# A change to a kernel

A Trainium2 kernel in Tile. Each change is traced through the code before it is run; then its result is given, and at the end why.

## The inputs

From the reference program:

~~~python
D_MODEL = 1024
BATCH = 1
SEQ = 512
DEPTH = 2
GRID_W = 64
CTX_LEN = 256
N_MOD = 9
D_FF = 2816
DEEPNORM_ALPHA = (2.0 * DEPTH) ** 0.25
DEEPNORM_BETA = (8.0 * DEPTH) ** -0.25
LN_EPS = 1e-6
GLA_HEADS = 4
GLA_DK = 32
GLA_DV = 64
GLA_GATE_RANK = 16
GLA_GATE_TAU = 16.0
GLA_CHUNK = 64
GLA_W = GLA_HEADS * GLA_DV
SWA_Q_HEADS = 8
SWA_KV_HEADS = 2
SWA_HEAD_DIM = 64
SWA_WINDOW = 128
SWA_BLOCK = 128
SWA_W = SWA_Q_HEADS * SWA_HEAD_DIM
ROPE_BASE = 10000.0
RWKV_HEADS = 4
RWKV_N = 64
RWKV_DECAY_RANK = 64
RWKV_A_RANK = 64
RWKV_GATE_RANK = 128
RWKV_GN_EPS = 64e-5
RWKV_W = RWKV_HEADS * RWKV_N
RWKV_SIZES = (RWKV_W, RWKV_W, RWKV_W, RWKV_DECAY_RANK, RWKV_DECAY_RANK,
              RWKV_A_RANK, RWKV_A_RANK, RWKV_GATE_RANK)
RWKV_IN = 3 * RWKV_W + 2 * RWKV_DECAY_RANK + 2 * RWKV_A_RANK + RWKV_GATE_RANK
D_IN = (2 * GLA_HEADS * GLA_DK + 2 * GLA_W + 2 * GLA_GATE_RANK
        + SWA_W + 2 * SWA_KV_HEADS * SWA_HEAD_DIM + RWKV_IN)
~~~

The reference program's inputs, by name, type and shape:

~~~text
x: float32 [1, 512, 1024]
c: float32 [1, 1024]
ctx: float32 [1, 256, 1024]
c_ctx: float32 [1024]
w_ada: float32 [2, 1024, 9216]
b_ada: float32 [2, 9216]
ffn1_wg: float32 [2, 1024, 2816]
ffn1_wu: float32 [2, 1024, 2816]
ffn1_wd: float32 [2, 2816, 1024]
ffn2_wg: float32 [2, 1024, 2816]
ffn2_wu: float32 [2, 1024, 2816]
ffn2_wd: float32 [2, 2816, 1024]
ln_g: float32 [2, 3, 1024]
ln_b: float32 [2, 3, 1024]
w_in: float32 [2, 1024, 2720]
w_out: float32 [2, 1024, 1024]
gla_gate_up: float32 [2, 2, 16, 128]
gla_gate_bias: float32 [2, 2, 128]
gla_norm_g: float32 [2, 256]
swa_sink: float32 [2, 8]
rwkv_mu: float32 [2, 1152]
rwkv_w0: float32 [2, 2, 256]
rwkv_w_up: float32 [2, 2, 64, 256]
rwkv_a0: float32 [2, 2, 256]
rwkv_a_up: float32 [2, 2, 64, 256]
rwkv_g_up: float32 [2, 128, 256]
rwkv_k_k: float32 [2, 256]
rwkv_k_a: float32 [2, 256]
rwkv_r_k: float32 [2, 4, 64]
rwkv_gn_g: float32 [2, 256]
rwkv_gn_b: float32 [2, 256]
~~~

## The kernel

This version passes the check below. Parts that the changes do not touch are left out, as marked.

~~~python
import math
from contextlib import ExitStack
import numpy as np
import concourse.bass as bass
import concourse.tile as tile
from concourse import mybir
F32 = mybir.dt.float32
BF16 = mybir.dt.bfloat16
F32R = mybir.dt.float32r
U32 = mybir.dt.uint32
AF = mybir.ActivationFunctionType
ALU = mybir.AluOpType
PSUM = bass.MemoryType.PSUM
DRAM = bass.MemoryType.DRAM
P = 128
D = 1024
KT = D // P
NX = 512
NC = 256
NT = NX + NC
DEPTH = 2
DFF = 2816
FT = DFF // P
GROUPS = (0, 4, 8, 12, 16, 19, 22)
GMAX = 5
NMOD = 9
ALPHA = (2.0 * DEPTH) ** 0.25
LN_EPS = 1e-6
GN_EPS = 64e-5
C0 = math.exp(-0.5)
TAU = 16.0
NEG = -1.0e30
V_BADA = 0
V_LNG = 72
V_LNB = 96
V_GB = 120
V_NG = 122
V_MU = 124
V_W0 = 133
V_A0 = 137
V_KK = 141
V_KA = 143
V_RK = 145
V_GG = 147
V_GNB = 149
V_SINK = 151
NV = 159
T_RW = 0
T_GQ = 9
T_GK = 10
T_GV = 11
T_GG = 13
T_SQ = 15
T_SK = 19
T_SV = 20
class Stream:
    def __init__(self, name, idx, n, side):
        self.name, self.idx, self.n, self.side = name, idx, n, side
        self.nb, self.nch, self.nseg = n // P, n // 32, n // 256
        self.alpha = None
X = Stream("x", 0, NX, "left")
C = Stream("c", 1, NC, "right")
def _consts():
# ... lines 64 to 104 left out
    c["i16"] = np.tile(np.eye(16, dtype=f)[None], (P, 1, 1))
# ... lines 106 to 143 left out
CONSTS = _consts()
class K:
    def __init__(self, ctx, tc, ins, out):
        self.ctx, self.tc, self.nc, self.ins, self.out = ctx, tc, tc.nc, ins, out
    def pool(self, es, name, side=None, bufs=1):
        return es.enter_context(self.tc.tile_pool(name=name, bufs=bufs, side=side))
    def setup(self):
        tc, nc, ctx = self.tc, self.nc, self.ctx
        self.cp = self.pool(ctx, "cp")
        self.wpool = {"m": (self.pool(ctx, "wm"), 2, 2)}
        self.stp = self.pool(ctx, "stp")
        self.open_psum(1, 3, 1)
        self.dp = ctx.enter_context(tc.tile_pool(name="dp", bufs=1, space=DRAM))
        X.up = self.pool(ctx, "upx")
        self.ces = ExitStack()
        C.up = self.pool(self.ces, "upc", "right")
        cc = self.cp.tile([P, KT, 2], F32, name="cc")
        nc.scalar.dma_start(cc, self.ins["cc"])
        self.sc = self.cp.tile([P, KT, 38], F32, name="sc")
        nc.vector.memset(self.sc, 0.0)
# ... lines 164 to 167 left out
        for l in range(DEPTH):
            v = self.cp.tile([P, NV], F32, name=f"vec{l}")
            nc.scalar.dma_start(v, self.ins["vec"][l])
            self.vec.append(v)
            self.ms.append([self.cp.tile([P, KT, 2], F32, name=f"ms{l}_{i}") for i in range(NMOD)])
            d = self.cp.tile([P, 34], F32, name=f"dv{l}")
# ... lines 174 to 179 left out
            nc.vector.tensor_scalar(d[:, 20:22], v[:, V_GB:V_GB + 2], -1.0, None, ALU.mult)
            self.dv.append(d)
        with ExitStack() as es:
            self.load_consts(self.pool(es, "tmp"), ("ones_s",))
            self.ones_r = self.cp.tile([P, P], F32R, name="ones_r")
            self.nc.scalar.activation(self.ones_r, self.c["ones_s"], AF.Copy)
        self.load_consts(self.cp, ("ident", "idp", "ones_m", "b64", "hm", "hs", "hq"))
        self.eps = self.cp.tile([P, 2], F32, name="eps")
        nc.vector.memset(self.eps[:, 0:1], LN_EPS)
        nc.vector.memset(self.eps[:, 1:2], GN_EPS)
        self.nsplit = 0
        self.nada, self.tail, self.pre = 8, None, {}
        self.wnames = []
        self.im1 = {s.name: [self.dp.tile([16, 4160], F32, name=f"im1{s.name}{i}") for i in range(2)] for s in (X, C)}
        self.im2 = {s.name: [self.dp.tile([16, 4160], F32, name=f"im2{s.name}{i}") for i in range(2)] for s in (X, C)}
        self.nbatch = 0
        self.rsd = [self.dp.tile([P, NX], F32, name=f"rsd{l}") for l in range(DEPTH)]
        self.spill = {(s.name, l): self.dp.tile([P, KT, s.n], F32, name=f"spill{s.name}{l}")
                      for s in (X, C) for l in range(DEPTH)}
    def load_consts(self, pool, names):
        for n in names:
            t = pool.tile(list(CONSTS[n].shape), F32, name=f"c_{n}")
            self.nc.scalar.dma_start(t, self.ins[f"c_{n}"])
            self.c[n] = t
    def open_psum(self, ln, mm, mi):
        self.pes = ExitStack()
        self.nbank = {"ln": ln, "mm": mm, "mi": mi}
        self.pm = self.psum_pool(self.pes, f"pm{mm}")
    def psum_pool(self, es, name):
        return es.enter_context(self.tc.tile_pool(name=name, bufs=1, space=PSUM))
    def pln(self, name):
        return self.pm.tile([P, 512], F32, name=name, tag="ln", bufs=self.nbank["ln"])
    def pmm(self, name):
        return self.pm.tile([P, 512], F32, name=name, tag="mm", bufs=self.nbank["mm"])
    def weights(self, es, s, raw, n):
        self.wpool["f"] = (self.pool(es, f"wf{s.name}{len(self.wnames)}", s.side), raw, n)
        self.wnames.append(0)
    def work_pool(self, es, s, name):
        pool = self.pool(es, name, s.side)
        self.load_consts(pool, ("eg",))
        s.eg = self.c["eg"]
        return pool
    def dump(self, name, t, n):
        pass
    def mark(self, name):
        pass
    def ada_chunk(self, l, ch):
# ... lines 227 to 231 left out
        ps = self.ada_ps
        for qt in range(4):
            w = self.wpool["f"][0].tile([P, 2, 256], F32, name=f"wa{l}_{ch}_{qt}", tag="wada", bufs=self.nada)
            nc.sync.dma_start(w, self.ins["ada"][l, ch, qt])
            for x in range(2):
                k = 2 * qt + x
                g = k % 4
                nc.tensor.matmul(ps[32 * g:32 * g + 32, :256], self.sc[:, k, 6 - 2 * cc:38 - 2 * cc], w[:, x, :],
                                 start=cc == 0 and k < 4, stop=cc == 3 and k >= 4)
        if cc < 3:
            return
        r = self.wpool["f"][0].tile([P, 2, 256], F32, name=f"adr{l}_{i}", tag="wada", bufs=self.nada)[:, 0]
        nc.vector.tensor_copy(r, ps[:, :256])
        def tail():
            for j in range(2):
                nc.tensor.matmul(ps[:, 256 + 8 * j:264 + 8 * j], r[:, j * P:(j + 1) * P], self.c["sel"],
                                 start=True, stop=True)
            b = self.vec[l][:, V_BADA + 8 * i:V_BADA + 8 * i + 8].rearrange("p (a j) -> p a j", j=2)
            nc.vector.tensor_tensor(self.ms[l][i].rearrange("p (a j) s -> p a j s", j=2),
                                    ps[:, 256:272].rearrange("p (j a s) -> p a j s", j=2, s=2),
                                    b.unsqueeze(3).to_broadcast([P, 4, 2, 2]), ALU.add)
        self.tail = tail
    def ada_tail(self):
        if self.tail is not None:
            t, self.tail = self.tail, None
            t()
    def ada_some(self, n):
        self.credit += n
        while self.credit >= 1 and self.pending:
            self.credit -= 1
            self.ada_chunk(*self.pending.pop(0))
    def ada_need(self, l, i):
        while any(x[0] < l or (x[0] == l and x[1] // 4 <= i) for x in self.pending):
            self.ada_chunk(*self.pending.pop(0))
        while self.pending and self.pending[0][1] % 4:
            self.ada_chunk(*self.pending.pop(0))
        self.ada_tail()
    def load_split(self, ap, k0, n, name, lane):
        nc = self.nc
        wp, nr, nw = self.wpool[lane]
        raw = wp.tile([P, 4, P], F32, name=f"r_{name}", tag="raw", bufs=nr)
        nc.sync.dma_start(raw[:, :n], ap[:, k0:k0 + n])
        hi = wp.tile([P, 4, P], F32R, name=f"h_{name}", tag="whi", bufs=nw)
        lo = wp.tile([P, 4, P], F32R, name=f"l_{name}", tag="wlo", bufs=nw)
        nc.scalar.activation(hi[:, :n], raw[:, :n], AF.Copy)
        self.nsplit += 1
        e = nc.vector if self.nsplit % 2 else nc.gpsimd
        e.tensor_tensor(lo[:, :n], raw[:, :n], hi[:, :n].bitcast(F32), ALU.subtract)
        return hi, lo
    def step(self, n):
        return 4 if n % 4 == 0 or n > 6 else (n + 1) // 2 if n > 4 else n
    def prefetch(self, ap, n, name, lane):
        step = self.step(n)
        for k0 in range(0, n, step):
            self.pre[name, k0] = self.load_split(ap, k0, min(step, n - k0), f"{name}_{k0}", lane)
    def products(self, outs, mh, ml, n, N, lane="f"):
        step = self.step(n)
        for k0 in range(0, n, step):
            w = min(step, n - k0)
            ws = [self.pre.pop((name, k0), None) or self.load_split(ap, k0, w, f"{name}_{k0}", lane) for _, ap, name in outs]
            for k in range(w):
                kk = k0 + k
                for (ps, _, _), (hi, lo) in zip(outs, ws):
                    for a, (wt, mv) in enumerate(((hi, mh), (lo, mh), (hi, ml))):
                        self.nc.tensor.matmul(ps[:, :N], wt[:, k, :], mv[kk][:, :N],
                                              start=kk == 0 and a == 0, stop=kk == n - 1 and a == 2)
    def product(self, ps, ap, mh, ml, n, N, name, lane="f"):
        nc = self.nc
        step = self.step(n)
        for k0 in range(0, n, step):
            w = min(step, n - k0)
            hi, lo = self.pre.pop((name, k0), None) or self.load_split(ap, k0, w, f"{name}_{k0}", lane)
            for k in range(w):
                for a, (wt, mv) in enumerate(((hi, mh), (hi, ml), (lo, mh))):
                    kk = k0 + k
                    nc.tensor.matmul(ps[:, :N], wt[:, k, :], mv[kk][:, :N],
                                     start=kk == 0 and a == 0, stop=kk == n - 1 and a == 2)
    def split(self, hi, lo, src):
        self.nc.scalar.activation(hi, src, AF.Copy)
        self.nc.gpsimd.tensor_tensor(lo, src, hi.bitcast(F32), ALU.subtract)
    def new_u(self, s, nm):
        s.uh = [s.up.tile([P, s.n], F32R, name=f"uh{s.name}{k}_{nm}", tag=f"uh{k}") for k in range(KT)]
        s.ul = [s.up.tile([P, s.n], F32R, name=f"ul{s.name}{k}_{nm}", tag=f"ul{k}") for k in range(KT)]
    def mod_vectors(self, s, l, i, ln):
        nc = self.nc
        nm = f"{s.name}{l}_{i}"
        sh, sc = self.ms[l][3 * i][:, :, s.idx], self.ms[l][3 * i + 1][:, :, s.idx]
        A = self.cp.tile([P, KT], F32, name=f"A{nm}", tag="mvA", bufs=3)
        B = self.cp.tile([P, KT], F32, name=f"B{nm}", tag="mvB", bufs=3)
# ... lines 321 to 331 left out
    def gate_vector(self, s, l, i):
        g = self.cp.tile([P, KT], F32, name=f"gt{s.name}{l}_{i}", tag="gt", bufs=3)
        self.nc.vector.tensor_scalar(g, self.ms[l][3 * i + 2][:, :, s.idx], 1.0 if i == 1 else 0.5, None, ALU.mult)
        return g
    def modulate(self, s, j, t, A, B, pool):
        nc = self.nc
        uf = pool.tile([P, s.n], F32, name="uf", tag="uf", bufs=2)
        nc.vector.tensor_scalar(uf, t, A[:, j:j + 1], B[:, j:j + 1], ALU.mult, ALU.add)
        self.split(s.uh[j], s.ul[j], uf)
    def ffn(self, s, l, f, pool, r, between=0, pmm=None, beside=False):
        nc = self.nc
        pmm = pmm or self.pmm
        i = 0 if f == 0 else 2
        n = s.n
        gt = None
        if f == 0 and l == 0:
            s.alpha = None
        self.mark(f"ffn{s.name}{l}{f}")
        H = {}
        def hidden(m):
            nm = f"{s.name}{l}{f}_{m}"
            if m == 0:
                pg, pu = pmm("pg" + nm), pmm("pu" + nm)
                self.products([(pg, self.ins["wg"][f, l, m], "g" + nm), (pu, self.ins["wu"][f, l, m], "u" + nm)],
                              s.uh, s.ul, KT, n)
            else:
                pg = pmm("pg" + nm)
                self.product(pg, self.ins["wg"][f, l, m], s.uh, s.ul, KT, n, "g" + nm)
                pu = pmm("pu" + nm)
                self.product(pu, self.ins["wu"][f, l, m], s.uh, s.ul, KT, n, "u" + nm)
            sg = pool.tile([P, n], F32, name="sg" + nm, tag="sg", bufs=2)
            if beside:
                nc.scalar.activation(sg, pg[:, :n], AF.Tanh, scale=0.5)
                nc.vector.scalar_tensor_tensor(sg, sg, 1.0, pg[:, :n], ALU.add, ALU.mult)
                nc.vector.scalar_tensor_tensor(sg, sg, 0.5, pu[:, :n], ALU.mult, ALU.mult)
            else:
                nc.scalar.activation(sg, pg[:, :n], AF.Silu)
                nc.vector.tensor_tensor(sg, sg, pu[:, :n], ALU.mult)
            h = pool.tile([P, n], F32R, name="hh" + nm, tag="hh", bufs=GMAX)
            hlo = pool.tile([P, n], F32R, name="hl" + nm, tag="hl", bufs=GMAX)
            self.split(h, hlo, sg)
            H[m] = h, hlo
            for j in range(2 * m, min(2 * m + 2, KT)):
                if s.alpha is not None:
                    s.alpha(j)
            self.ada_some(between)
        hidden(0)
        for gi, (k0, k1) in enumerate(zip(GROUPS[:-1], GROUPS[1:])):
            for m in range(k0 + 1, min(k1 + 1, FT)):
                hidden(m)
            if gt is None:
                self.ada_need(l, 3 * i + 2)
                gt = self.gate_vector(s, l, i)
            if k1 == FT:
                self.ada_need(l, 0)
            hh, hl = zip(*(H.pop(m) for m in range(k0, k1)))
            for j in range(KT):
                py = pmm(f"py{s.name}{l}{f}_{gi}_{j}")
                self.product(py, self.ins["wd"][f, l, j, :, k0:k1], hh, hl, k1 - k0, n, f"d{s.name}{l}{f}_{gi}_{j}")
                nc.vector.scalar_tensor_tensor(r[j], py[:, :n], gt[:, j:j + 1], r[j], ALU.mult, ALU.add)
                if gi == len(GROUPS) - 3:
# ... lines 393 to 395 left out
    def ln_shift(self, s, j, r, pool):
        nc = self.nc
        n = s.n
        if j == 0:
            s.shift = pool.tile([P, n], F32, name="shift", tag="shift")
            ps = self.pln("shift")
            h = pool.tile([P, n], F32R, name="shr", tag="uf", bufs=2)
            nc.scalar.activation(h, r[0], AF.Copy)
            nc.tensor.matmul(ps[:, :n], self.ones_r, h, start=True, stop=True)
            nc.scalar.activation(s.shift, ps[:, :n], AF.Copy)
        nc.gpsimd.tensor_tensor(r[j], r[j], s.shift, ALU.subtract)
    def ln_stat(self, s, j, r, pool):
        nc = self.nc
        n = s.n
        if j == 0:
            s.acc1 = pool.tile([P, n], F32, name="acc1", tag="sg", bufs=2)
            s.acc2 = pool.tile([P, n], F32, name="acc2", tag="sg", bufs=2)
# ... lines 413 to 415 left out
        s.sq = pool.tile([P, n], F32, name="sq", tag="uf", bufs=2)
# ... lines 417 to 421 left out
        if j == KT - 4:
            t = self.cp.tile([P, 1], F32, name="sqt", tag="sqt")
            nc.scalar.activation(t, s.acc2[:, 0:1], AF.Sqrt)
    def ln_apply(self, s, r, pool):
        nc = self.nc
        n = s.n
        self.mark("ln" + s.name)
        q = n // 4
        sv = self.pln("lnst"), self.pmm("lnsq")
        def stat(a, t, start, stop):
            for g in range(4):
                nc.tensor.matmul(sv[a][32 * g:32 * g + 32, :q], self.c["ones_m"], t[:, g * q:(g + 1) * q],
                                 start=start, stop=stop)
        def spread(ps, t):
            for g in range(4):
                nc.tensor.matmul(ps[:, g * q:(g + 1) * q], s.eg[:, g, :], t, start=True, stop=True)
        stat(0, s.acc1, True, False)
        stat(0, r[KT - 2], False, False)
        stat(1, s.acc2, True, False)
        stat(0, r[KT - 1], False, True)
        stat(1, s.sq, False, True)
        ms = pool.tile([P, 3, q], F32, name="lnms", tag="uf", bufs=2)
        nc.vector.tensor_copy(ms[:, 0], sv[0][:, :q])
        nc.scalar.activation(ms[:, 2], sv[0][:, :q], AF.Square)
        nc.vector.tensor_tensor(ms[:, 1], sv[1][:, :q], ms[:, 2], ALU.subtract)
        nc.scalar.activation(ms[:, 1], ms[:, 1], AF.Sqrt, bias=self.eps[:, 0:1])
        nc.vector.reciprocal(ms[:, 2], ms[:, 1])
        mean, rs = s.shift, pool.tile([P, n], F32, name="lnrs", tag="uf", bufs=2)
        mb = self.pmm("lnm")
        spread(mb, ms[:, 0])
        nc.scalar.activation(mean, mb[:, :n], AF.Copy)
        b = self.pln("lnb")
        spread(b, ms[:, 2])
        nc.scalar.activation(rs, b[:, :n], AF.Copy)
        for j in range(3, KT):
            nc.gpsimd.tensor_tensor(r[j], r[j], mean, ALU.subtract)
        return mean, rs
    def ln_next(self, s, l, i, ln, r, pool, rdst=None):
        nc = self.nc
        self.ada_need(l, 3 * i + 1)
        A, B = self.mod_vectors(s, l, i, ln)
        ll, li = ln
        ag = self.cp.tile([P, 2, KT], F32, name=f"ag{s.name}{l}_{i}", tag="agx" if s is X and i == 1 else "ag", bufs=1 if s is X and i == 1 else 3)
# ... lines 465 to 467 left out
        if i == 1:
            self.prefetch(self.ins["win"][l, 6], KT, f"i{s.name}{l}_6", "m")
        else:
            f = i // 2
            for w, x in (("wg", "g"), ("wu", "u")):
                self.prefetch(self.ins[w][f, l, 0], KT, f"{x}{s.name}{l}{f}_0", "f")
        mean, rs = self.ln_apply(s, r, pool)
        for j in range(KT):
            hi, lo = s.uh[j], s.ul[j]
            if j < 3:
                nc.vector.tensor_tensor(r[j], r[j], mean, ALU.subtract)
            t = pool.tile([P, s.n], F32, name="ut", tag="hh", bufs=GMAX)
            nc.vector.scalar_tensor_tensor(t, r[j], A[:, j:j + 1], rs, ALU.mult, ALU.mult)
            if j in (2, 5):
                nc.scalar.activation(t, t, AF.Identity, bias=B[:, j:j + 1])
                self.split(hi, lo, t)
            else:
                nc.scalar.activation(hi, t, AF.Identity, bias=B[:, j:j + 1])
                last = nc.vector.scalar_tensor_tensor(lo, t, B[:, j:j + 1], hi.bitcast(F32), ALU.add, ALU.subtract)
        def alpha(j):
            nc.vector.scalar_tensor_tensor(r[j], r[j], ag[:, 0, j:j + 1], rs, ALU.mult, ALU.mult)
            nc.scalar.activation(r[j], r[j], AF.Identity, bias=ag[:, 1, j:j + 1])
        if rdst is None:
            s.alpha = alpha
# ... lines 492 to 496 left out
        else:
            with self.tc.issue_after(last.ins):
                for j in range(KT):
                    alpha(j)
                    nc.scalar.dma_start(rdst[:, j, :], r[j])
    def ln_out(self, s, r, pool):
        nc = self.nc
        v = self.vec[DEPTH - 1]
        mean, rs = self.ln_apply(s, r, pool)
        for j in range(KT):
            if j < 3:
                nc.vector.tensor_tensor(r[j], r[j], mean, ALU.subtract)
            nc.vector.scalar_tensor_tensor(r[j], r[j], v[:, V_LNG + 16 + j:V_LNG + 17 + j], rs, ALU.mult, ALU.mult)
            nc.scalar.activation(r[j], r[j], AF.Identity, bias=v[:, V_LNB + 16 + j:V_LNB + 17 + j])
            nc.sync.dma_start(self.out[j * P:(j + 1) * P, :], r[j])
    def pmi(self, name):
        return self.pm.tile([P, 512], F32, name=name, tag="mi", bufs=self.nbank["mi"])
    def inproj(self, s, l, m, bank=None):
        ps = (bank or self.pmi)(f"pi{s.name}{l}_{m}")
        self.product(ps, self.ins["win"][l, m], s.uh, s.ul, KT, s.n, f"i{s.name}{l}_{m}", "m")
        return ps
    def rms(self, sq, n, w, psm, name, eps):
        nc, c = self.nc, self.c
        q = n // 4
        ps = psm("rs" + name)
        st = ps[:, 512:512 + q]
        for g in range(4):
            nc.tensor.matmul(st[32 * g:32 * g + 32, :], c["hm"], sq[:, g * q:(g + 1) * q], start=True, stop=True)
        nc.scalar.activation(w, st, AF.Sqrt, bias=eps)
        nc.vector.reciprocal(w, w)
        nc.vector.tensor_tensor(sq.rearrange("p (g t) -> p g t", g=4), w.unsqueeze(1).to_broadcast([P, 4, q]),
# ... lines 528 to 530 left out
    def rw_feature(self, s, l, m, pool, dst, bank):
        nc = self.nc
        n = s.n
        ps = self.inproj(s, l, m, bank)
        F = pool.tile([P, n + 2], F32, name=f"rwF{l}_{m}", tag="rwF")
        S = pool.tile([P, n], F32, name=f"rwS{l}_{m}", tag="rwS")
        nc.gpsimd.memset(F[:, 0:1], 0.0)
        nc.gpsimd.memset(F[:, n + 1:n + 2], 0.0)
        nc.scalar.activation(F[:, 1:n + 1], ps[:, :n], AF.Copy)
        nc.gpsimd.tensor_tensor(S, F[:, 0:n], F[:, 2:n + 2], ALU.add)
        d = self.dv[l]
        nc.scalar.activation(dst, ps[:, :n], AF.Copy, scale=d[:, 9 + m:10 + m])
        nc.vector.scalar_tensor_tensor(dst, S, d[:, m:m + 1], dst, ALU.mult, ALU.add)
    def rwkv(self, s, l, wy, y, state, lanes=None, psi=None):
        nc, c = self.nc, self.c
        vec = self.vec[l]
        n = s.n
        nm = f"{s.name}{l}"
        self.mark("rwkv" + nm)
        alone = lanes is not None
        with ExitStack() as es:
            if alone:
                fp, lanes = lanes
            else:
                fp = self.pool(es, f"rwf{nm}", s.side)
                sp = self.pool(es, f"rws{nm}", s.side)
                pp = self.psum_pool(es, f"rwp{nm}")
                lanes = [(sp, lambda name: pp.tile([P, 512], F32, name=name, tag="l", bufs=3))] * 2
            self.load_consts(fp, ("rwm", "lvm", "rst64", "i16"))
            wup = fp.tile([P, 256], F32, name="wup")
            aup = fp.tile([P, 256], F32, name="aup")
            gup = fp.tile([P, 256], F32, name="gup")
            nc.sync.dma_start(wup, self.ins["wup"][l])
            nc.sync.dma_start(aup, self.ins["aup"][l])
            nc.sync.dma_start(gup, self.ins["gup"][l])
            T = [{}, {}]
            if l == 0:
                z = lanes[0][0].tile([P, 520], F32, name="zero", tag="GM")
# ... lines 569 to 571 left out
            def feature(name, m, p=None):
                t = fp.tile([P, n], F32, name=f"{name}_{m}", tag=name, bufs=1 if p is None else 2)
                self.rw_feature(s, l, m, lanes[0][0], t, psi)
                for q in ((0, 1) if p is None else (p,)):
                    T[q][name] = t
                return t
            class Lane:
                pass
            def lane(p):
                ln = Lane()
                ln.p, ln.T, ln.y = p, T[p], y[p]
                ln.sp, ln.psm = lanes[p]
                ln.fsp = lanes[0][0]
                ln.w = (wup, aup, gup)
                ln.wy, ln.VU, ln.vts, ln.seen, ln.seenp, ln.state = wy, None, set(), set(), set(), state
                if wy:
                    T[p]["pr"] = fp.tile([P, n], F32, name=f"pr{p}", tag="pr", bufs=2 if alone else 1)
                return ln
            def project(p):
                sp, psm = lanes[0][0], lanes[p][1]
                kx = feature("kx", 2 + p, p)
                k = fp.tile([P, n], F32, name=f"kk{p}", tag="kk", bufs=2)
                sq = sp.tile([P, n], F32, name=f"ksq{p}", tag="rwS")
# ... lines 595 to 600 left out
                nc.vector.scalar_tensor_tensor(k, kx, vec[:, V_KK + p:V_KK + p + 1], k, ALU.mult, ALU.mult)
                T[p]["kk"] = k
                yield
                if wy:
                    feature("rr", p, p)
                    yield
                feature("vv", 4 + p, p)
                yield
            pairs = ((0, 1), (1, 0)) if s is X else ((0, 0),)
            def batch(ln, segs):
                return self.rw_batch(s, l, ln, segs, segs is pairs[-1])
            feature("zw", 6)
            nc.scalar.activation(T[0]["zw"], T[0]["zw"], AF.Tanh)
            feature("za", 7)
            if alone:
                a = lane(0)
                ba = batch(a, pairs[0])
                next(ba)
# ... lines 619 to 621 left out
            def others():
                for _ in project(1):
                    yield
                if wy:
                    feature("zg", 8)
                    nc.scalar.activation(T[0]["zg"], T[0]["zg"], AF.Tanh, scale=0.5)
                    nc.vector.tensor_scalar(T[0]["zg"], T[0]["zg"], 0.5, 0.5, ALU.mult, ALU.add)
                    yield
            def finish(ln):
                if wy:
                    self.mark("  rwout" + nm)
                    self.rw_out(s, l, ln)
                    self.dump(f"{s.name}mix{6 + ln.p}_{l}", ln.y, n)
            if alone:
                for _ in ba:
                    pass
                b = lane(1)
                bb = batch(b, pairs[0])
                next(bb)
# ... lines 641 to 653 left out
            for p in range(2):
                ln = lane(p)
                for segs in pairs:
                    for _ in batch(ln, segs):
                        pass
                    yield
                finish(ln)
    def rw_values(self, ln, nm, seg, dst):
        nc = self.nc
        pv = ln.psm("tv" + nm)
        for a in range(2):
            t0 = seg * 256 + a * P
            nc.tensor.transpose(pv[:, a * P:(a + 1) * P], ln.T["vv"][:, t0:t0 + P], self.c["ident"])
        for d in dst:
            for c2 in range(2):
                hs = slice(64 * c2, 64 * c2 + 64)
                nc.scalar.activation(ln.VU[hs, d, c2::2].rearrange("p a h t -> p a (h t)"),
                                     pv[hs, :256].rearrange("p (a t) -> p a t", a=2), AF.Copy)
    def rw_inverse16(self, s, ln, GM, Xt, new):
# ... lines 673 to 679 left out
        B = GM[:, :, :, :, 1, :].rearrange("p d h a t -> p (d h a) t")
# ... lines 681 to 683 left out
        N, M = sq16(new("sg", [272], 2)), new("sg", [272], 2)
# ... lines 685 to 688 left out
        Y = new("TY", [512])
        T = Y[:, 272:336]
# ... lines 691 to 693 left out
        AX = mybir.AxisListType.X
# ... lines 695 to 713 left out
        O = sq16(new("sg", [272], 2))
# ... lines 715 to 720 left out
    def rw_batch(self, s, l, ln, segs, end):
# ... lines 722 to 724 left out
        wup, aup, _ = ln.w
        nm = f"{s.name}{l}{p}{segs[0]}"
        self.mark("  batch" + nm)
        W = 256
        sl = [slice(g * W, g * W + W) for g in segs]
        pc = slice(p * P, (p + 1) * P)
        H = [slice(0, 64), slice(64, 128)]
        def new(tag, shape, bufs=1):
            return sp.tile([P] + shape, F32, name=f"{tag}{nm}", tag=tag, bufs=bufs)
        r4 = lambda a: a.rearrange("p (c t) -> p c t", c=4)
        ra = lambda a: a.rearrange("p (a c t) -> p a c t", a=2, c=2)
        KB = new("KB", [2, 2, 4, 64])
        kt, bt = KB[:, :, :, 0::3, :], KB[:, :, :, 1:3, :]
        KR = new("KR", [2, 12, 64])
        L = new("L", [2, W])
        er = new("er", [2, 4, 65])
        HB = new("HB", [2, 2, 4, 64])
# ... lines 742 to 744 left out
            nc.tensor.matmul(ps[:, 0:256], wup[H[d], pc], T["zw"][H[d], sl[d]], start=True, stop=True)
            nc.tensor.matmul(ps[:, 256:512], aup[H[d], pc], T["za"][H[d], sl[d]], start=True, stop=True)
# ... lines 747 to 755 left out
        DC = []
# ... lines 757 to 770 left out
        VU = [ln.VU[:, i] for i in vi]
# ... lines 772 to 785 left out
                nc.vector.tensor_tensor(kap[:, :, 1 - c2], ra(T["kk"][:, sl[d]])[:, :, c2], ek[:, :, c2], ALU.mult)
# ... lines 787 to 799 left out
        GM = new("GM", [2, 2, 2, 6, 64])
# ... lines 801 to 826 left out
        R = new("KB", [2, 2, 2, 2, 64])
# ... lines 828 to 851 left out
        for lv in range(2):
            ML = new("ML", [512]).rearrange("p (i t) -> p i t", t=64)
            nc.gpsimd.tensor_tensor(ML, GM[:, :, :, :, 1, :].rearrange("p d h a t -> p (d h a) t"),
                                    c["lvm"][:, lv].unsqueeze(1).to_broadcast([P, 8, 64]), ALU.mult)
            TT = new("TY", [512]).rearrange("p (i t) -> p i t", t=64)
# ... lines 857 to 861 left out
            Y = new("TY", [512]).rearrange("p (i t) -> p i t", t=64)
# ... lines 863 to 879 left out
        RP = new("HB", [2, 2, 4, 64])
        PSI = new("L", [2, 4, 64])
# ... lines 882 to 917 left out
        pz = ln.psm("cz" + nm).rearrange("p (n d t) -> p n d t", n=4, d=2)
        py = None
# ... lines 920 to 923 left out
        for n in range(4):
# ... lines 925 to 938 left out
            if not fin:
                if s is C and end and n == 3:
                    zn = self.stp.tile([P, 2, 64], F32, name=f"Z{nm}{n}", tag=f"Zst{p}")
                else:
                    zn = sp.tile([P, 2, 64], F32, name=f"Z{nm}{n}", tag="Z", bufs=2)
# ... lines 944 to 951 left out
    def rw_out(self, s, l, ln):
# ... lines 953 to 955 left out
        sq = ln.fsp.tile([P, n], F32, name=f"rosq{l}{p}", tag="rwS")
        ps = ln.psm("rom")
# ... lines 958 to 975 left out
    def gla(self, s, l, wy, o, state, env, psi=None):
# ... lines 977 to 979 left out
        nm = f"{s.name}{l}"
        self.mark("gla" + nm)
        if True:
# ... lines 983 to 987 left out
            w = wp.tile([P, 4, P], F32, name=f"r_z{nm}", tag="raw", bufs=nr)
# ... lines 989 to 995 left out
            z = ep.tile([P, n], F32, name="glz", tag="glz")
            nc.scalar.activation(z, ps[:, :n], AF.Copy)
            ps = self.inproj(s, l, T_GK, psi)
            kq = ep.tile([P, 2, n], F32, name=f"glkq{nm}", tag="glkq")
# ... lines 1000 to 1005 left out
            def gates(m):
                ps = self.inproj(s, l, T_GG + m, psi)
                g = ep.tile([P, n], F32, name=f"glg{m}", tag=f"glx{m}" if env["early"] is None else f"glg{m}")
                nc.scalar.activation(g, ps[:, :n], AF.Tanh, scale=0.5)
                nc.vector.scalar_tensor_tensor(g, g, 1.0, ps[:, :n], ALU.add, ALU.mult)
                gate.append(g)
# ... lines 1012 to 1020 left out
            full = lambda t, b=1, pool=sp: pool.tile([P, n], F32, name=f"{t}{nm}", tag=t, bufs=b)
            self.load_consts(fp, ("glm", "rst32"))
            gu = fp.tile([P, 256], F32, name="ggu")
            nc.sync.dma_start(gu, self.ins["ggu"][l])
            vtok = fp.tile([P, nb, 256], F32, name="glvt")
            def values(m):
                ps = self.inproj(s, l, T_GV + m, psi)
                v = full("gla_e")
                nc.vector.tensor_copy(v, ps[:, :n])
                pt = psm("glvt")[:, 0:512].rearrange("p (a t) -> p a t", t=P)
                for tb in range(nb):
                    nc.tensor.transpose(pt[:, tb, :], v[:, tb * P:(tb + 1) * P], c["ident"])
                nc.scalar.activation(vtok[:, :, m * P:(m + 1) * P], pt[:, :nb, :], AF.Copy)
# ... lines 1034 to 1038 left out
            cc = fp.tile([P, 2, n], F32, name=f"glc{nm}", tag="glc")
            for d in range(2):
                a, e = full("glKS", 2), full("gla_e")
                x = fp.tile([P, n], F32, name=f"glx{d}", tag=f"glx{d}")
# ... lines 1043 to 1058 left out
            for d in range(2):
# ... lines 1060 to 1062 left out
                if wy:
                    Q = fp.tile([P, n], F32, name=f"glqd{d}")
# ... lines 1065 to 1067 left out
                Dc = sp.tile([P, nch], F32, name=f"glD{d}")
                nc.vector.tensor_copy(Dc, cv(ed)[:, :, end])
                D.append(Dc)
                h = fp.tile([P, n], F32, name=f"glkh{d}")
# ... lines 1072 to 1075 left out
            def double(w):
                for d in range(2):
                    Dv = D[d].rearrange("p (m s) -> p m s", s=2)
                    kv = kh[d].rearrange("p (m s t) -> p m s t", s=2, t=w)
                    bc = [P, n // (2 * w), w]
                    nc.vector.tensor_tensor(kv[:, :, d], kv[:, :, d], Dv[:, :, 1 - d:2 - d].to_broadcast(bc), ALU.mult)
                    if wy:
                        qv = qd[d].rearrange("p (m s t) -> p m s t", s=2, t=w)
                        nc.gpsimd.tensor_tensor(qv[:, :, 1 - d], qv[:, :, 1 - d], Dv[:, :, d:d + 1].to_broadcast(bc), ALU.mult)
                    D2 = sp.tile([P, n // (2 * w)], F32, name=f"glD{d}_{w}")
                    nc.vector.tensor_tensor(D2, Dv[:, :, 0], Dv[:, :, 1], ALU.mult)
                    D[d] = D2
            def states():
                Sall, kt = [], []
                pt = psm("glkt").rearrange("p (d a t) -> p d a t", d=2, t=P)
                for d in range(2):
                    for tb in range(nb):
                        nc.tensor.transpose(pt[:, d, tb, :], kh[d][:, tb * P:(tb + 1) * P], c["ident"])
                    kt.append(sp.tile([P, nb, P], F32, name=f"glkt{d}", tag="glkt", bufs=2))
# ... lines 1095 to 1098 left out
                U = psm("glU").rearrange("p (d a t) -> p d a t", d=2, t=64)
# ... lines 1100 to 1104 left out
                for d in range(2):
                    S = fp.tile([P, nb, 64], F32, name=f"glS{d}")
# ... lines 1107 to 1111 left out
                    for a, b in zip(order, order[1:] + [None]):
                        if b is None:
                            if s is X:
                                break
                            dst = self.stp.tile([P, 64], F32, name=f"glSe{d}_{l}", tag=f"glSe{d}")
# ... lines 1117 to 1129 left out
            Acc = ep.tile([P, 4, nb, 32], F32, name="glA", tag="glz")
# ... lines 1131 to 1149 left out
            for lv in range(5):
                hb = 1 << lv
                v4 = lambda a: a.rearrange("p (m s t) -> p m s t", s=2, t=hb)
                QS = full("glQS", 2)
                sh = [P, n // (2 * hb), hb]
                if lv == 0:
                    nc.gpsimd.tensor_copy(v4(QS)[:, :, 0, :], v4(lg[1])[:, :, 0, :])
                    nc.gpsimd.tensor_copy(v4(QS)[:, :, 1, :], v4(lg[0])[:, :, 1, :])
                    KS = k
                else:
                    KS = full("glKS", 2)
# ... lines 1161 to 1174 left out
            A = [w.tile([P, 2, nb, P], F32, name=f"glB{p}", tag=t) for p, (w, t) in enumerate(((ep, "glkq"), (fp, "glc")))]
# ... lines 1176 to 1229 left out
            for p in range(2):
                w = sp.tile([P, n // 4], F32, name=f"glw{p}", tag="glw")
# ... lines 1232 to 1235 left out
    def swa_tables(self, s, pool):
        if s is X:
            self.load_consts(pool, ("rope", "prm"))
    def swa_in(self, s, l, m, t, pool, psm, psi):
        nc, c = self.nc, self.c
        ps = self.inproj(s, l, m, psi)
        nc.scalar.activation(t, ps[:, :s.n], AF.Copy)
        if s is X and m != T_SV:
# ... lines 1244 to 1248 left out
            w = pool.tile([P, NX], F32, name="ropet", tag="ropet", bufs=1)
# ... lines 1250 to 1254 left out
    def swa(self, s, l, wy, o, state, es, psm, pss, side, kv):
# ... lines 1256 to 1259 left out
        nm = f"{s.name}{l}"
        self.mark("swa" + nm)
        if True:
            fp = self.pool(es, f"swf{nm}", side)
            sp = self.pool(es, f"sws{nm}", side, 2)
            if s is X:
                idb = fp.tile([P, P], BF16, name="idb" + nm)
                nc.vector.tensor_copy(idb, c["ident"])
                swf = sp.tile([P, 2, P], F32, name="swf" + nm, tag="ropet", bufs=1)
                nc.scalar.dma_start(swf, self.ins["c_swm"])
                swm = fp.tile([P, 2, P], BF16, name="swm" + nm)
                nc.vector.tensor_copy(swm, swf)
            def stacked(a, m, name):
                t = fp.tile([P, 2, 2, m], F32R, name=name + nm)
                for g in range(2):
                    src = a[64 * g:64 * g + 64, :m]
                    own, other = slice(64 * g, 64 * g + 64), slice(64 - 64 * g, 128 - 64 * g)
                    for hs in (own, other):
                        nc.scalar.activation(t[hs, g, 0], src, AF.Copy)
                    nc.vector.tensor_tensor(t[own, g, 1], src, t[own, g, 0].bitcast(F32), ALU.subtract)
                    nc.gpsimd.tensor_tensor(t[other, g, 1], src, t[own, g, 0].bitcast(F32), ALU.subtract)
                return t
            k, v = kv
            vtok = (self.stp if s is C else fp).tile([P, nb, P], F32, name=f"swvt{nm}", tag="swvt" + s.name)
# ... lines 1284 to 1292 left out
            KC = stacked(state["k"], NC, "swKC")
            KX = stacked(k, n, "swKX") if s is X else None
            sink8 = fp.tile([P, 8], F32, name="swsk" + nm)
            nc.vector.tensor_scalar(sink8, vec[:, V_SINK:V_SINK + 8], 1.0 / sc, None, ALU.mult)
            def queries(j):
                q = o[j]
                QS = sp.tile([P, 2, n], F32R, name=f"swQS{j}", tag="swQS", bufs=2)
                for g in range(2):
                    own, other = slice(64 * g, 64 * g + 64), slice(64 - 64 * g, 128 - 64 * g)
                    nc.scalar.activation(QS[own, g], q[own], AF.Copy)
                    e = nc.vector if g else nc.gpsimd
                    e.tensor_tensor(QS[other, g], q[own], QS[own, g].bitcast(F32), ALU.subtract)
                return QS
            yield
            nxt = queries(0)
            for j in range(4):
                QS, nxt = nxt, queries(j + 1) if j < 3 else None
                for qb in range(nb):
# ... lines 1311 to 1316 left out
                    PT = sp.tile([P, 2, 5, P], F32, name="swPT", tag="swPT")
                    ws = []
                    for g in range(2):
                        h = j + 4 * g
                        qs = QS[:, g, qb * P:(qb + 1) * P]
                        st = sp.tile([P, 4], F32, name="swst", tag="swst", bufs=4)
                        e = sp.tile([P, 642], F32, name="swSs", tag="swSs", bufs=4)
                        S = pss("swS")
# ... lines 1325 to 1360 left out
    def mix(self, s, l, alone, state):
        wy = s is X or l < DEPTH - 1
        nm = f"{s.name}{l}"
        with ExitStack() as es:
            mo = [None] * KT
            def outs(name, js):
                if not wy:
                    return
                mp = self.pool(es, f"{name}{nm}", s.side)
                for j in js:
                    mo[j] = mp.tile([P, s.n], F32, name=f"mo{j}_{nm}")
            def bank(pool, tag, bufs, w=512):
                return lambda name: pool.tile([P, w], F32, name=name, tag=tag, bufs=bufs)
# ... lines 1374 to 1406 left out
            else:
# ... lines 1408 to 1414 left out
                with ExitStack() as e2:
# ... lines 1416 to 1421 left out
                    k = (self.stp if s is C else wi).tile([P, s.n], F32, name=f"swk{nm}", tag="swk" + s.name)
                    v = wi.tile([P, s.n], F32, name="swv", tag="swv")
# ... lines 1424 to 1438 left out
    def wout(self, s, l, r, pool):
# ... lines 1440 to 1443 left out
        gt = self.gate_vector(s, l, 1)
        if s is X:
            rs = pool.tile([P, n], F32, name="rsb", tag="hl", bufs=GMAX)
# ... lines 1447 to 1458 left out
    def first(self, s, between):
        nc = self.nc
        with ExitStack() as es:
            rp = self.pool(es, f"r{s.name}0", s.side)
            pool = self.work_pool(es, s, f"f{s.name}0")
            r = [rp.tile([P, s.n], F32, name=f"r{s.name}0_{j}") for j in range(KT)]
            self.weights(es, s, 8 if s is C else 4, 3 if s is C else 2)
            self.ada_need(0, 1)
            A, B = self.mod_vectors(s, 0, 0, None)
# ... lines 1468 to 1472 left out
            with ExitStack() as e2:
                pmm = None
                if s is C:
                    pp = self.psum_pool(e2, "mmc")
                    pmm = lambda name: pp.tile([P, 512], F32, name=name, tag="mmc", bufs=2)
                self.ffn(s, 0, 0, pool, r, between, pmm, s is X)
            self.ln_next(s, 0, 1, (0, 0), r, pool, self.spill[s.name, 0])
    def rest(self, s, l, between):
        with ExitStack() as es:
            rp = self.pool(es, f"r{s.name}{l + 1}", s.side)
            pool = self.work_pool(es, s, f"f{s.name}{l + 1}")
            r = [rp.tile([P, s.n], F32, name=f"r{s.name}{l + 1}_{j}") for j in range(KT)]
# ... lines 1485 to 1513 left out
def layout(inputs):
# ... lines 1515 to 1521 left out
    def cols(w):
        L, kk, mm = w.shape
        return w.reshape(L, kk // P, P, mm // P, P).transpose(0, 3, 2, 1, 4)
# ... lines 1525 to 1551 left out
    def put(c0, x):
        n = x.shape[1] // P
        v[:, :, c0:c0 + n] = x.reshape(DEPTH, n, P).transpose(0, 2, 1)
# ... lines 1555 to 1571 left out
    return m
def build(tc, ins, out):
    with ExitStack() as ctx:
        K(ctx, tc, ins, out).run()
def kernel(**inputs):
# ... lines 1577 to 1579 left out
    arrays, ins = {}, {}
    for name, a in layout(inputs).items():
        arrays[f"in_{name}"] = a
        ins[name] = nc.dram_tensor(f"in_{name}", a.shape, mybir.dt.from_np(a.dtype), kind="ExternalInput").ap()
    out = nc.dram_tensor("out_0", (D, NX), F32, kind="ExternalOutput").ap()
# ... lines 1585 to 1589 left out
~~~

## The check

Each version is built for the chip and then run in the instruction-level simulator with its race detector on. The run must end, and the outputs must be finite and agree with the reference within bounds. A version can fail by a data race, a semaphore race, a deadlock, NaN or inf, wrong values, a read of memory that it has not written, or a refusal by the build. The simulator fills memory that was never written with NaN and refuses most reads of bytes that still belong to an earlier tile. Tile gives a tile its slot at its first write; tiles of one tag take their slots in the order in which the code first writes them, while other ready work may be reordered; a deadlock over slots is found when the kernel is built.

## Change 1, to the kernel above

~~~diff
--- before.py
+++ after.py
@@ -286,15 +286,18 @@
             self.pre[name, k0] = self.load_split(ap, k0, min(step, n - k0), f"{name}_{k0}", lane)
     def products(self, outs, mh, ml, n, N, lane="f"):
         step = self.step(n)
-        for k0 in range(0, n, step):
-            w = min(step, n - k0)
-            ws = [self.pre.pop((name, k0), None) or self.load_split(ap, k0, w, f"{name}_{k0}", lane) for _, ap, name in outs]
-            for k in range(w):
-                kk = k0 + k
-                for (ps, _, _), (hi, lo) in zip(outs, ws):
-                    for a, (wt, mv) in enumerate(((hi, mh), (lo, mh), (hi, ml))):
-                        self.nc.tensor.matmul(ps[:, :N], wt[:, k, :], mv[kk][:, :N],
-                                              start=kk == 0 and a == 0, stop=kk == n - 1 and a == 2)
+        ws = {}
+        for k in range(n):
+            if k % step == 0:
+                for _, ap, name in outs:
+                    ws[name, k] = self.pre.pop((name, k), None) or self.load_split(ap, k, min(step, n - k), f"{name}_{k}", lane)
+            for ps, _, name in outs:
+                for i, wt in enumerate(ws[name, k - k % step]):
+                    self.nc.tensor.matmul(ps[:, :N], wt[:, k % step, :], mh[k][:, :N], start=k == 0 and i == 0, stop=False)
+        for k in range(n):
+            for ps, _, name in outs:
+                self.nc.tensor.matmul(ps[:, :N], ws[name, k - k % step][0][:, k % step, :], ml[k][:, :N],
+                                      start=False, stop=k == n - 1)
     def product(self, ps, ap, mh, ml, n, N, name, lane="f"):
         nc = self.nc
         step = self.step(n)
@@ -350,7 +353,7 @@
         H = {}
         def hidden(m):
             nm = f"{s.name}{l}{f}_{m}"
-            if m == 0:
+            if m == 0 and self.wpool["f"][2] >= 4:
                 pg, pu = pmm("pg" + nm), pmm("pu" + nm)
                 self.products([(pg, self.ins["wg"][f, l, m], "g" + nm), (pu, self.ins["wu"][f, l, m], "u" + nm)],
                               s.uh, s.ul, KT, n)
@@ -467,23 +470,23 @@
         self.new_u(s, f"{l}_{i}")
         if i == 1:
             self.prefetch(self.ins["win"][l, 6], KT, f"i{s.name}{l}_6", "m")
+            if s is X:
+                self.prefetch(self.ins["win"][l, 7], KT, f"i{s.name}{l}_7", "f")
         else:
             f = i // 2
             for w, x in (("wg", "g"), ("wu", "u")):
                 self.prefetch(self.ins[w][f, l, 0], KT, f"{x}{s.name}{l}{f}_0", "f")
         mean, rs = self.ln_apply(s, r, pool)
+        ts = []
         for j in range(KT):
-            hi, lo = s.uh[j], s.ul[j]
             if j < 3:
                 nc.vector.tensor_tensor(r[j], r[j], mean, ALU.subtract)
-            t = pool.tile([P, s.n], F32, name="ut", tag="hh", bufs=GMAX)
+            t = pool.tile([P, s.n], F32, name="ut", tag="hh" if j < GMAX else "hl", bufs=GMAX)
             nc.vector.scalar_tensor_tensor(t, r[j], A[:, j:j + 1], rs, ALU.mult, ALU.mult)
-            if j in (2, 5):
-                nc.scalar.activation(t, t, AF.Identity, bias=B[:, j:j + 1])
-                self.split(hi, lo, t)
-            else:
-                nc.scalar.activation(hi, t, AF.Identity, bias=B[:, j:j + 1])
-                last = nc.vector.scalar_tensor_tensor(lo, t, B[:, j:j + 1], hi.bitcast(F32), ALU.add, ALU.subtract)
+            nc.scalar.activation(s.uh[j], t, AF.Identity, bias=B[:, j:j + 1])
+            ts.append(t)
+        for j in range(KT):
+            last = nc.vector.scalar_tensor_tensor(s.ul[j], ts[j], B[:, j:j + 1], s.uh[j].bitcast(F32), ALU.add, ALU.subtract)
         def alpha(j):
             nc.vector.scalar_tensor_tensor(r[j], r[j], ag[:, 0, j:j + 1], rs, ALU.mult, ALU.mult)
             nc.scalar.activation(r[j], r[j], AF.Identity, bias=ag[:, 1, j:j + 1])
@@ -528,10 +531,11 @@
                                 c["hq"].unsqueeze(2).to_broadcast([P, 4, q]), ALU.mult)
         nc.tensor.matmul(ps[:, :n], c["hs"], sq, start=True, stop=True)
         return ps[:, :n]
-    def rw_feature(self, s, l, m, pool, dst, bank):
+    def rw_feature(self, s, l, m, pool, dst, bank, ps=None):
         nc = self.nc
         n = s.n
-        ps = self.inproj(s, l, m, bank)
+        if ps is None:
+            ps = self.inproj(s, l, m, bank)
         F = pool.tile([P, n + 2], F32, name=f"rwF{l}_{m}", tag="rwF")
         S = pool.tile([P, n], F32, name=f"rwS{l}_{m}", tag="rwS")
         nc.gpsimd.memset(F[:, 0:1], 0.0)
@@ -569,9 +573,9 @@
                 nc.gpsimd.memset(z, 0.0)
                 for x in self.im2[s.name]:
                     nc.sync.dma_start(x.rearrange("a b -> (a b)").rearrange("(p e) -> p e", e=520), z)
-            def feature(name, m, p=None):
+            def feature(name, m, p=None, ps=None):
                 t = fp.tile([P, n], F32, name=f"{name}_{m}", tag=name, bufs=1 if p is None else 2)
-                self.rw_feature(s, l, m, lanes[0][0], t, psi)
+                self.rw_feature(s, l, m, lanes[0][0], t, psi, ps)
                 for q in ((0, 1) if p is None else (p,)):
                     T[q][name] = t
                 return t
@@ -609,9 +613,14 @@
             pairs = ((0, 1), (1, 0)) if s is X else ((0, 0),)
             def batch(ln, segs):
                 return self.rw_batch(s, l, ln, segs, segs is pairs[-1])
-            feature("zw", 6)
+            pz = [None, None]
+            if s is X:
+                pz = [(b or self.pmi)(f"pi{nm}_{m}") for b, m in ((psi, 6), (psi or lanes[0][1], 7))]
+                self.products([(ps, self.ins["win"][l, m], f"i{nm}_{m}") for ps, m in zip(pz, (6, 7))],
+                              s.uh, s.ul, KT, n, "m")
+            feature("zw", 6, ps=pz[0])
             nc.scalar.activation(T[0]["zw"], T[0]["zw"], AF.Tanh)
-            feature("za", 7)
+            feature("za", 7, ps=pz[1])
             if alone:
                 a = lane(0)
                 ba = batch(a, pairs[0])
~~~

### Trace

1. Hunks, in order.
 - `products`: loads every weight block into `ws`, runs all `mh` matmuls first (hi and lo stationary), then all `ml` matmuls using hi alone. Touches tags `raw`, `whi` and `wlo`, and one PSUM bank per output.
 - `hidden`: `products` for m == 0 only if `self.wpool["f"][2] >= 4`.
 - `ln_next`: for X at i == 1, prefetches `win[l, 7]` in lane "f". The `ut` tiles use tag `hh` for j < 5 and `hl` for j = 5..7. The `ul` writes move to a second loop.
 - `rw_feature` and `feature`: an optional ready `ps`.
 - `rwkv`: for X, features 6 and 7 are formed by one `products` call on two banks.

2. `products` arithmetic, n = 8. `step(8)` returns 4. At k = 0 and k = 4 each name gets a block, so the keys are (name,0) and (name,4). `ws[name, k - k % step]` gives block 0 for k = 0..3 and block 4 for k = 4..7; `wt[:, k % step, :]` is in 0..3. The pair is `(hi, lo)`, so `enumerate` yields hi with i = 0 and lo with i = 1.
 - Start is set only at k == 0, i == 0. The second loop has `start=False`, and stop falls at k == 7.
 - Each output has 16 + 8 = 24 products, the same three terms as before: hi·mh, lo·mh, hi·ml.
 - Two groups are open together. Does one start clear the other's bits? Each `ps` is its own 2 KiB tile, [P, 512] F32, hence its own bank. The Trainium skill on PSUM states that the clear covers only the bank that holds the output, so the groups do not meet.

3. Slots for `products` in `ffn`. Hi blocks now live until the second loop: two names times two blocks is four `whi` tiles. With fewer than four slots the fourth load would wait on a tile still to be read. The new guard `self.wpool["f"][2] >= 4` excludes this. In `first`, n is 3 for C and 2 for X, so both take `product`.

4. Does the `product` path fit the prefetch order? `ln_next` prefetches g0, g4, u0, u4. `product` for `pg` consumes g0 then g4, and `pu` comes after. With three slots, u4 waits on g0, whose readers are all in `pg` and need no u block. No cycle. The weights call in `rest` is left out; either side of the guard is consistent.

5. `ln_next` tiles. First loop: t0..t4 take the five `hh` slots; t5, t6, t7 take three of the five `hl` slots. All eight remain live for the second loop, and no ninth is asked for. Both tags hold [P, n] 4-byte tiles already, so there is no growth. Earlier holders are hidden activations, whose `wd` products precede this call. `rsb` also uses `hl`, and its readers are in `wout`.

6. Values. `s.uh[j]` = t + B rounded to F32R on ScalarE. Then `(t + B) - uh` goes to `ul` on VectorE. That was already the form for six of eight j; now 2 and 5 use it as well, and t itself is no longer altered in place. `last` is bound on the last trip, j = 7, before `issue_after(last.ins)`. `alpha` then overwrites r[j] only after t was formed from it.

7. Keys for win 7. The prefetch stores `f"i{s.name}{l}_7"` at k0 = 0 and 4; `products` pops `f"i{nm}_{m}"` with `nm = f"{s.name}{l}"`, the same string. Blocks of 6 occupy the two `m` slots and blocks of 7 occupy two `f` slots, so holding all four hi tiles is possible. No load is issued through lane "m" in this call.

8. Lifetime of the win 7 tiles. `first` enters the `wf` pool in its `es`; `ln_next` is its last statement, so the pool closes before `rwkv` reads those tiles. Are the bytes handed on too early? Tracing ends before releases are formed: a tile's release depends on all its accessors, and scheduling is done when the context exits. Later matmuls on hi and lo are therefore accessors that hold the release back. New left-side tiles over those bytes wait for them.

9. Could that wait close a cycle? SBUF tiles written before `products` in `rwkv` are the constants, `wup`, `aup`, `gup` and `z`. The matmuls read none of them: they need `uh`, `ul` (pool `upx`), the prefetched weights and two banks. `zw`, F and S follow the matmuls. The loads can wait while the matmuls go ahead. Whether the builder objects to a tile of a closed pool as such is not shown; this stays a risk.

10. Banks for 6 and 7. With `psi` None, 6 takes `pmi` (one slot) and 7 takes `lanes[0][1]`, which without given lanes has `bufs=3`. With `psi` given, both come from it, and two slots are needed. `mix` is left out there, so the count cannot be read. In both cases the tile is at least 512 wide and `ps[:, :n]` with n = 512 fits one bank.

11. `rw_feature` with `ps`: F and `dst` read `ps[:, :n]` by ScalarE after the stop matmul; Tile sees the tile dependency. C passes `pz = [None, None]` and keeps the old path, consuming prefetched 6 through `product`. C never prefetches 7, so no stale key remains.

12. Weighing. Arithmetic, slots and keys close. The riskiest new access is the read of the win 7 weights after the `wf` pool has closed, closed by the release depending on all accessors; next is a `psi` with a single slot, which no printed line shows. If either goes wrong, a slot deadlock is the likeliest form. The forecast is a narrow pass.

Verdict before the run: it passes the check (chance of passing: 56 in 100).

### Result

The version passed the check. It also gave the right result on a Trainium2 chip.

## Why change 1 passed

A near version deadlocked:

~~~text
DeadlockException: Deadlock detected!
Tile agx1_1_28201 (needed by I-28202, InstTensorScalarPtr from kernel.py::468) is waiting for a slot of tag 'agx' of pool 'cp' (bufs=1); all of that tag's slots are held by agx0_1_9565.
Tile h_gx00_0_4_6338 (needed by I-6340, InstActivation from kernel.py::276) is waiting for a slot of tag 'whi' of pool 'wfx1' (bufs=2); all of that tag's slots are held by h_gx00_0_0_6310, h_ux00_0_0_6316.
Tile r_ux00_1_0_6443 (needed by I-6444, InstDMACopy from kernel.py::273) is waiting for a slot of tag 'raw' of pool 'wfx1' (bufs=4); all of that tag's slots are held by r_gx00_0_4_6336, r_gx00_1_0_6406, r_gx00_1_4_6424, r_ux00_0_4_6342.
[cut]
~~~

From that version to this one:

~~~diff
--- before.py
+++ after.py
@@ -354,5 +354,5 @@
         def hidden(m):
             nm = f"{s.name}{l}{f}_{m}"
-            if m == 0:
+            if m == 0 and self.wpool["f"][2] >= 4:
                 pg, pu = pmm("pg" + nm), pmm("pu" + nm)
                 self.products([(pg, self.ins["wg"][f, l, m], "g" + nm), (pu, self.ins["wu"][f, l, m], "u" + nm)],
~~~

The easiest place to break was the new `products`. Its second loop, `ws[name, k - k % step][0]`, reads every hi block again, so with `n` = 8, `step` = 4 and two names all four `whi` tiles must be live together. Tile cannot give a slot again before its holder's last reader. The message, which lists both earlier holders, agrees with that rule.

For X, `first` calls `self.weights(es, s, 8 if s is C else 4, 3 if s is C else 2)`, so lane "f" has two `whi` slots. The near version sent m == 0 through `products` anyway. Its message names the pair: `h_gx00_0_4_6338` waits on `whi` (bufs=2), held by `h_gx00_0_0_6310` and `h_ux00_0_0_6316`. Both holders are still owed to the `ml` loop, which is traced after the load that waits. The `raw` and `agx` lines are likely consequences further on.

Here `self.wpool["f"][2] >= 4` sends X (2) and C (3) in `first` to `product`, which finishes with each block before the next is needed. The remaining unguarded call in `rwkv` holds four hi tiles too, but they come from two pools: feature 6 in the two slots of `wm`, feature 7 prefetched through lane "f".

The trace in hindsight. The forecast was right. Step 3 decided it: four live `whi` tiles and a guard that, in `ffn`, keeps pools of two or three slots out of `products`.

One phrase there is false for X: "With fewer than four slots the fourth load would wait". With two slots the third hi tile, `h_gx00_0_4`, waits first, as the message prints; the fourth is right only for three slots.

Step 12 named the read of the win 7 tiles after the `wf` pool closes as the riskiest new access; the run shows that read builds and runs correctly. It also shows that the `psi` banks left open in step 10 suffice, and that the path taken in `rest`, left open in step 4, is sound, though not which path that is. Those steps rested on left-out lines of `mix` and `rest`.

To carry over. When matmuls are reordered so that a second loop reads the same weight tiles again, count the tiles live until that loop and compare them with the tag's slots for every caller's pool, taking the smallest.
